# A change to a kernel

A Trainium2 kernel in raw Bass. Each change is traced through the code before it is run; then its result is given, and at the end why.

## The inputs

From the reference program:

~~~python
D_MODEL = 1024
BATCH = 1
SEQ = 512
DEPTH = 1
DEC_BATCH = 1
DEC_SEQ = 256
PAST_LEN = 128
DIL_PAIRS = ((128, 1), (512, 4), (2048, 16))
N_DIL_GROUPS = 3
A_HEADS_PER_GROUP = 4
A_HEADS = N_DIL_GROUPS * A_HEADS_PER_GROUP
A_HEAD_DIM = 64
A_QKV = A_HEADS * A_HEAD_DIM
A_OUT = A_HEADS_PER_GROUP * A_HEAD_DIM
Q_BLOCK = 128
NEG_INF = -1e30
N_REL_BUCKETS = 32
REL_MAX_DISTANCE = 1024
GLA_HEADS = 4
GLA_K_WIDTH = D_MODEL // 2
GLA_V_WIDTH = D_MODEL
GLA_DK = GLA_K_WIDTH // GLA_HEADS
GLA_DV = GLA_V_WIDTH // GLA_HEADS
GATE_RANK = 16
GATE_TAU = 16.0
GLA_CHUNK = 64
N_GROUPS = 4
EXPERTS_PER_GROUP = 8
N_EXPERTS = N_GROUPS * EXPERTS_PER_GROUP
EXPERT_FF = 256
TOP_K_INNER = 2
EPS = 1e-6
SPLITS = (A_QKV, A_QKV, A_QKV, GLA_K_WIDTH, GLA_K_WIDTH, GLA_V_WIDTH, GLA_V_WIDTH, GATE_RANK, GATE_RANK, D_MODEL, D_MODEL)
IN_WIDTH = sum(SPLITS)
kernel_name = 'hybrid_dilated_gla_hmoe_encoder'
_drawn_inputs = setup_inputs
def setup_inputs(seed: int = 0) -> dict:
    key = jax.random.key(seed)
    ks = jax.random.split(key, 24)
    nrm = lambda k, shape, s: jax.random.normal(k, shape, jnp.float32) * s
    L = DEPTH
    return {
        'x_prompt': nrm(ks[0], (BATCH, SEQ, D_MODEL), 1.0),
        'x_sample': nrm(ks[1], (DEC_BATCH, DEC_SEQ, D_MODEL), 1.0),
        'norm_mix': 1.0 + nrm(ks[2], (L, D_MODEL), 0.02),
        'w_in': nrm(ks[3], (L, D_MODEL, IN_WIDTH), D_MODEL ** -0.5),
        'rel_bias': nrm(ks[4], (N_REL_BUCKETS, A_HEADS), 0.5),
        'w_gate_f': nrm(ks[5], (L, GATE_RANK, GLA_K_WIDTH), GATE_RANK ** -0.5),
        'b_gate_f': nrm(ks[6], (L, GLA_K_WIDTH), 0.1),
        'w_gate_b': nrm(ks[7], (L, GATE_RANK, GLA_K_WIDTH), GATE_RANK ** -0.5),
        'b_gate_b': nrm(ks[8], (L, GLA_K_WIDTH), 0.1),
        'gla_norm': 1.0 + nrm(ks[9], (L, GLA_DV), 0.02),
        'w_proj_a': nrm(ks[10], (L, A_OUT, D_MODEL), A_OUT ** -0.5),
        'w_proj_b': nrm(ks[11], (L, GLA_V_WIDTH, D_MODEL), GLA_V_WIDTH ** -0.5),
        'w_out': nrm(ks[12], (L, D_MODEL, D_MODEL), D_MODEL ** -0.5),
        'norm_moe': 1.0 + nrm(ks[13], (L, D_MODEL), 0.02),
        'w_router_group': nrm(ks[14], (L, D_MODEL, N_GROUPS), D_MODEL ** -0.5),
        'b_router_group': nrm(ks[15], (L, N_GROUPS), 0.01),
        'w_router_expert': nrm(ks[16], (L, D_MODEL, N_EXPERTS), D_MODEL ** -0.5),
        'b_router_expert': nrm(ks[17], (L, N_EXPERTS), 0.01),
        'w_exp_gate': nrm(ks[18], (L, N_EXPERTS, D_MODEL, EXPERT_FF), D_MODEL ** -0.5),
        'w_exp_up': nrm(ks[19], (L, N_EXPERTS, D_MODEL, EXPERT_FF), D_MODEL ** -0.5),
        'w_exp_down': nrm(ks[20], (L, N_EXPERTS, EXPERT_FF, D_MODEL), EXPERT_FF ** -0.5),
        'norm_final': 1.0 + nrm(ks[21], (D_MODEL,), 0.02),
    }
def setup_inputs(seed=0):
    import zlib
    import numpy as np
    out = dict(_drawn_inputs(seed))
    spreads = {}
    factors = {'gla_norm': 3.179,
     'b_router_group': 53.866,
     'b_router_expert': 10.261,
     'norm_final': 7.541}
    for name, (base, spread) in spreads.items():
        noise = np.random.default_rng([zlib.crc32(name.encode()), seed]).standard_normal(out[name].shape)
        drawn = base * np.exp(spread * noise) if base else spread * noise
        out[name] = __import__('jax').numpy.asarray(drawn.astype(out[name].dtype))
    for name, factor in factors.items():
        out[name] = (out[name] * factor).astype(out[name].dtype)
    return out
~~~

## The kernel

This version passes the check below. Parts that the changes do not touch are left out, as marked.

~~~python
from contextlib import ExitStack
import concourse.bass as bass
from concourse import mybir
F32, F32R, I32, U32 = mybir.dt.float32, mybir.dt.float32r, mybir.dt.int32, mybir.dt.uint32
ALU = mybir.AluOpType
ACT = mybir.ActivationFunctionType
AX = mybir.AxisListType
P = 128
D = 1024
KD = D // P
S_PROMPT, S_SAMPLE = 512, 256
T = S_PROMPT + S_SAMPLE
NT = T // P
HALF = T // 2
SEQS = ((0, S_PROMPT // P), (S_PROMPT // P, S_SAMPLE // P))
NG = 3
AH = 4
HD = 64
AW = AH * HD
GH = 4
DK, DV = 128, 256
CH = 64
NCH = T // CH
RANK = 16
G2, G3 = 2 * RANK, 6 * RANK
NE, NGRP, EPG, FF = 32, 4, 8, 256
NR = NGRP + NE
WRING = 3
SGR = 4
OVER = 11
SLOTS = NE + OVER
OEVEN = OVER + OVER % 2
NEG = -1e30
EPS = 1e-6
NBK = 32
VEC = 3 * P
NV = 1 + 2 * (NG - 1)
ROW = AW + 2 * AH
SKIP = 4096
C_QA, C_KA, C_VA = 0, 768, 1536
C_QB, C_KB, C_VB, C_OG = 2304, 2816, 3328, 4352
C_GATE = 5376
C_MA, C_MB = 5408, 6432
BANKS = 8
BEGUN, EARLY_K = 3, 6
WARM = 14
BT = 3
FILL = 36
GW = 256
class Jobs:
    def __init__(self):
        self.by, self.count = [], {"act": 0, "dve": 0}
        self.evac = []
    def new(self, engine):
        self.by.append(engine)
        self.count[engine] += 1
        self.evac.append(self.count[engine])
        return len(self.by) - 1
class Step:
    def __init__(self, kind=None, a=None, b=None, d=None, dest=None, first=None, g=None, h=None, half=None,
                 heads=None, i=None, k=None, ktiles=None, lo=None, n=None, nc=None, q=None, s=None, t=None,
                 u=None, width=None):
        self.kind, self.a, self.b, self.d, self.dest, self.first, self.g = kind, a, b, d, dest, first, g
        self.h, self.half, self.heads, self.i, self.k, self.ktiles, self.lo = h, half, heads, i, k, ktiles, lo
        self.n, self.nc, self.q, self.s, self.t, self.u, self.width = n, nc, q, s, t, u, width
        self.job = self.sc = self.pt = self.pv = self.hi = self.prev = self.seq = None
        self.which = {"kind": kind, "a": a, "d": d, "dest": dest, "first": first, "h": h, "i": i, "s": s}
def interleave(a, b):
    out, j = [], 0
    for i, s in enumerate(a):
        out.append(s)
        while j < len(b) and (j + 1) * len(a) <= (i + 1) * len(b) + len(b) - 1 and j * len(a) < (i + 1) * len(b):
            out.append(b[j])
            j += 1
    return out + b[j:]
def plan():
    steps = []
    S = Step
    def groups():
        g = []
        for a in range(NG):
            g += [("q", a), ("k", a), ("v", a)]
        g += [("gate", 0)]
        for h in range(GH):
            g += [("qkb", h), ("vb", h)]
        g += [("og", h) for h in range(GH)]
        for m in range(4):
            g += [("ma", m), ("mb", m), ("pa", m), ("pb", m)]
        g += [("out", m) for m in range(4)]
        return g
# ... lines 91 to 120 left out
    def units(a):
        u = []
        for first, n in SEQS:
            for t in range(n):
                i = first + t
                if a == 0:
                    lo, hi = (P // 2 if t == 0 else 0), (3 * P // 2 if t == n - 1 else 2 * P)
                    ktiles = [x for x in (i - 1, i, i + 1) if first <= x < first + n]
                    u += [S(a=a, i=i, heads=[h], lo=lo, width=hi - lo, ktiles=ktiles, first=first) for h in range(AH)]
                else:
                    u += [S(a=a, i=i, heads=[h, h + 2], lo=0, width=P, ktiles=[i], first=i) for h in range(2)]
        return u
# ... lines 133 to 170 left out
    def heavy(h):
        r = [S(kind="kot", h=h, q=q) for q in range(3)]
        for first, n in SEQS:
            nc_ = 2 * n
            r += [S(kind="state", h=h, first=first, nc=nc_, t=t, d=d) for t in range(nc_ - 1) for d in range(2)]
            for t in range(n + 1):
                if t < n:
                    r.append(S(kind="intra", h=h, i=first + t, first=first, n=n))
                if t:
                    r.append(S(kind="o", h=h, i=first + t - 1, first=first, n=n))
        return r
# ... lines 182 to 193 left out
            steps.append(S(kind="decay2", h=h + 1))
            steps += proj("qkb", h + 2) if h + 2 < GH else proj("og", 0)
        else:
            og = proj("og", 1)
            steps += r[0:3] + og[0:1] + interleave(r[3:], og[1:])
    steps.append(S(kind="gstat"))
    obT = lambda h: [S(kind="obT", h=h, i=i) for i in range(NT)]
    for h in (2, 3):
        r = proj("og", h)
        for i in range(NT):
            steps += [r[i], S(kind="ob", h=h, i=i)]
            if i % 2:
                steps.append(S(kind="ob", h=0, i=3 * (h - 2) + i // 2))
        steps += r[NT:]
    steps += interleave([S(kind="ob", h=1, i=i) for i in range(NT)] + obT(0) + obT(1) + obT(2) + obT(3), proj("ma", 0) + proj("mb", 0))
    for m in range(4):
        for name in ("ma", "mb", "pa", "pb") if m else ("pa", "pb"):
            r = proj(name, m)
            if m == 3 and name == "pb":
                r = r[0:4] + [S(kind="mixT", k=k) for k in range(KD - 2, KD)] + r[4:]
            steps += r
            if m == 3 and name == "mb":
                steps += [S(kind="mixT", k=k) for k in range(KD - 2)]
    steps += [S(kind="ts_begin", g=gnum["out", 0], i=i, dest=("out", 0)) for i in range(BEGUN)]
    steps += proj("out", 0) + proj("out", 1)
    r2, r3 = proj("out", 2), proj("out", 3)
    one = lambda kind, i: [S(kind=kind, i=i)]
    h2T = lambda i: [S(kind="h2T", i=i, half=h) for h in range(2)]
    normed = lambda i: one("norm2", i) + one("h2", i)
    steps += r2[0:2] + r3[0:1] + normed(0) + r3[1:2] + normed(1)
    steps += h2T(0) + r2[2:3] + one("router", 0) + h2T(1) + r3[2:3] + normed(2) + one("router", 1)
    steps += r2[3:4] + h2T(2) + r3[3:4] + normed(3) + one("router", 2) + one("route", 0)
    steps += r2[4:5] + h2T(3) + r3[4:5] + one("norm2", 4) + one("router", 3) + one("rank", 0)
    steps += r2[5:6] + h2T(4) + r3[5:6] + one("h2", 4) + normed(5) + one("router", 4) + h2T(5)
    steps += [S(kind="table_begin")] + one("router", 5) + one("route", 1) + one("rank", 1) + [S(kind="table")]
    jobs = Jobs()
    act_evacuates = {"q", "k", "v", "qkb", "vb", "og", "ma", "mb"}
    last_of_group = {}
    for s in steps:
        if s.kind in ("ws", "ts"):
            s.job = jobs.new("act" if s.dest[0] in act_evacuates else "dve")
            last_of_group[s.g] = s.job
        elif s.kind in ("vec", "pv", "z", "kot", "h2T"):
            s.job = jobs.new("act")
        elif s.kind in ("hT", "sc", "oaT", "state", "intra", "o", "obT", "router", "rank", "table"):
            s.job = jobs.new("dve")
        elif s.kind == "pt":
            s.job = jobs.new("act" if s.u.n % 2 else "dve")
        if s.kind == "sc":
            s.u.sc = s.job
        elif s.kind == "pt":
            s.u.pt = s.job
        elif s.kind == "pv":
            s.u.pv = s.job
    for s in steps:
        if s.kind == "ts_begin":
            s.job = [x for x in steps if x.kind == "ts" and x.dest == s.dest and x.i == s.i][0].job
        elif s.kind == "table_begin":
            s.job = [x for x in steps if x.kind == "table"][0].job
    n = 0
    for s in steps:
        if s.kind in ("hT", "oaT", "obT"):
            n += 1
            s.hi = n
    for s in steps:
        if s.kind == "vst":
            s.seq = 2 * (NT * (s.a - 1) + s.i) + s.half
# ... lines 261 to 272 left out
def build(nc, A, outs):
    steps, glist, gnum, units, jobs, last_of_group = plan()
    NU = len(units)
# ... lines 276 to 281 left out
    with ctx:
        BASE = 16512
        KB = 1024
        def at(name, shape, dtype, kb):
            off = BASE + int(kb * KB)
            size = 4
            for x in shape[1:]:
                size *= x
            assert off + size <= 229344, (name, off + size)
            return nc.alloc_sbuf_tensor_at(name, shape, dtype, offset=off)
        small = [0]
        def const(name, shape, dtype=F32):
            t = at(name, shape, dtype, small[0] / KB)
            size = 4
            for x in shape[1:]:
                size *= x
            small[0] += -(-size // 32) * 32
            assert small[0] <= 8 * KB, small[0]
            return t
# ... lines 301 to 366 left out
        junk2 = at("junk2", [P, D], F32, 112)
        h2 = at("h2", [P, NT, D], F32, 168)
        g_moe = at("g_moe", [P, D], F32, 192)
        h2T = at("h2T", [P, 2, KD, P], F32, 104)
        wr = at("wr", [P, KD, NR], F32, 204)
        r_bias = at("r_bias", [P, NR], F32, 205.5)
        g_rows = at("g_rows", [P, KD], F32, 205.75)
        route_kb = [136.0]
        def route(name, shape, dtype=F32):
            t = at(name, shape, dtype, route_kb[0])
            size = 4
            for x in shape[1:]:
                size *= x
            route_kb[0] += -(-size // 32) * 32 / KB
            return t
# ... lines 382 to 408 left out
        before = route("before", [P, NT + 1, NE])
# ... lines 410 to 436 left out
        KHALF = KD // 2
        SHARES = ("front", "back", "down")
# ... lines 439 to 441 left out
        m_x = at("m_x", [P, 2, D], F32, 128)
        m_y = at("m_y", [P, 2, D], F32, 164)
        m_xT_hi = at("m_xT_hi", [P, 2, KD, P], F32R, 172)
        m_xT_lo = at("m_xT_lo", [P, 2, KD, P], F32R, 180)
# ... lines 446 to 453 left out
        psum = [ctx.enter_context(nc.psum_tensor(f"bank{b}", [P, 512], F32)) for b in range(BANKS)]
        bank = lambda job: psum[job % BANKS]
        vec_d = nc.dram_tensor("vec_d", (NV * AH, VEC), F32, kind="Internal").ap()
        rep_d = nc.dram_tensor("rep_d", (NV * AH * P, VEC), F32, kind="Internal").ap()
        att_d = nc.dram_tensor("att_d", (2 * T, ROW), F32, kind="Internal").ap()
        h2_d = nc.dram_tensor("h2_d", (T, D), F32, kind="Internal").ap()
        y_d = nc.dram_tensor("y_d", (2 * T, D), F32, kind="Internal").ap()
        def sem(name):
            return ctx.enter_context(nc.semaphore(name))
# ... lines 463 to 482 left out
        x1_in = [sem(f"x1_in{i}") for i in range(NT)]
        sq2, var2, std2, h2_done, h2_out = sem("sq2"), sem("var2"), sem("std2"), sem("h2_done"), sem("h2_out")
        act_chain, dve_chain, pool_chain, pe_chain = sem("act_chain"), sem("dve_chain"), sem("pool_chain"), sem("pe_chain")
        rconst, route_neg, route_exp, route_neg2, route_exp2 = (
# ... lines 487 to 496 left out
        y_mm, y_done = sem("y_mm"), sem("y_done")
        y_out = [sem("y_out0"), sem("y_out1")]
        results_in, y_copied = sem("results_in"), sem("y_copied")
        x_ready, y_ready, x_first = sem("x_ready"), sem("y_ready"), sem("x_first")
# ... lines 501 to 505 left out
        B_XT, B_GU, B_AT, B_Y = (0, 1), (2, 3), (4, 7), (5, 6)
        LOOPED = 4
        FIRST, TURN = 2, 2 * WRING
        def first_tiles(eng_fori, body):
            def one(e):
                body(e, e % 2, e // 2, e % WRING, e // WRING)
            for e in range(FIRST):
                one(e)
            with eng_fori(0, LOOPED) as turn:
                for c in range(FIRST, FIRST + TURN):
                    body(turn * TURN + c, c % 2, turn * WRING + c // 2, c % WRING, turn * 2 + c // WRING)
            for e in range(FIRST + LOOPED * TURN, NE):
                one(e)
        def later(r, u, n):
            return (r + n) % WRING, u + (r + n) // WRING
        def ahead(e, n):
            return not isinstance(e, int) or e + n < NE
        def first(e):
            return isinstance(e, int) and e == 0
        def beyond(eng, body):
            eng.wait_ge(over_done, 1)
            n_over = eng.value_load(over_row[0:1, OVER:OVER + 1], min_val=0, max_val=OVER)
            with eng.Fori(0, OVER) as j:
                with eng.If(n_over > j):
                    body(j + NE, j, j + NE // 2, j + (NE - 1) // WRING + 1)
            return n_over
        seen = {}
        def need(who, eng, s, value):
            if seen.get((eng, s.name), 0) < value:
                seen[eng, s.name] = value
                who.wait_ge(s, value)
        counts = {"act": 0, "dve": 0, "pool": 0}
        chains = {"act": act_chain, "dve": dve_chain, "pool": pool_chain}
        def evac_done(who, eng, job):
            by = jobs.by[job]
            need(who, eng, act_evac if by == "act" else dve_evac, jobs.evac[job])
        def evac_sem(job):
            return act_evac if jobs.by[job] == "act" else dve_evac
        MAX, SUM = slice(AW, AW + AH), slice(AW + AH, ROW)
        def by_class(dst, src, half):
            parts = []
            for first, n in SEQS:
                lo, hi = max(first * P, half * HALF), min((first + n) * P, (half + 1) * HALF)
                if lo < hi:
                    u0, cnt = (lo - first * P) // n, (hi - lo) // n
                    d = dst[:, first * P:(first + n) * P].rearrange("p (r u) -> p r u", r=n)
                    parts.append((d[:, :, u0:u0 + cnt],
                                  src[:, lo - half * HALF:hi - half * HALF].rearrange("p (u r) -> p r u", r=n)))
            return parts
        def class_tokens(x, s):
            first, n = SEQS[0] if s.i < SEQS[1][0] else SEQS[1]
            ks = slice(KD // 2 * s.half, KD // 2 * (s.half + 1))
            return x[:, ks, first * P:(first + n) * P].rearrange("p k (u r) -> p k r u", r=n)[:, :, s.i - first, :].bitcast(F32)
        v_tiles = [s.job for s in steps if s.kind == "ts" and s.dest[0] == "v" and s.dest[1]]
        def stage_free(who, eng, s):
            if s.seq >= 2 and s.half == 0:
                need(who, eng, v_half, s.seq // 2)
            elif s.seq >= 2:
                need(who, eng, mm, v_tiles[s.seq // 2 - 1] + 1)
        def x_rows(i):
            if i < S_PROMPT // P:
                return A["x_prompt"][0, i * P:(i + 1) * P, :]
            i -= S_PROMPT // P
            return A["x_sample"][0, i * P:(i + 1) * P, :]
        def bcast(ap1d, n):
            return bass.AP(ap1d.tensor, ap1d.offset, [[0, P], [1, n]])
# ... lines 572 to 589 left out
        def group_shape(g):
            name, _ = glist[g]
            return (2 if name == "pa" else KD), (G3 if name == "gate" else GW)
        def dve_splits(g):
            return g == 0 or glist[g - 1][0] == "pa" or g > gnum["out", 0]
        block = ctx.enter_context(nc.Block())
        @block.sync
        def _(sp):
            E_ = "sp"
            def load_group(g):
                for src, kb, c0, n in group_parts(g):
                    sp.dma_start(raw[:, g % 2, 0:kb, c0:c0 + n],
                                 src.rearrange("(k p) n -> p k n", p=P)).then_inc(raw_in[g % 2], 16)
# ... lines 603 to 611 left out
            def replicate_vectors():
                need(sp, E_, act_evac, jobs.evac[find(kind="vec")[-1].job])
                sp.dma_start(vec_d.rearrange("(a h) n -> h a n", a=NV), vecs[:, :, :]).then_inc(vec_out, 16)
                sp.wait_ge(vec_out, 16)
                sp.dma_start(bass.AP(rep_d.tensor, 0, [[P * VEC, NV * AH], [VEC, P], [1, VEC]]),
                             bass.AP(vec_d.tensor, 0, [[VEC, NV * AH], [0, P], [1, VEC]])).then_inc(rep_out, 16)
            def bias_tables():
                sp.wait_ge(rep_out, 16)
                for v in range(NV):
                    out, width = (table[0][:, :, :], 2 * P) if v == 0 else (table[1 + (v - 1) // 2][:, (v - 1) % 2, :, :], P)
                    sp.dma_start(out, bass.AP(rep_d.tensor, v * AH * P * VEC + P - 1,
                                              [[VEC - 1, P], [P * VEC, AH], [1, width]])).then_inc(table_in, 16)
                for d, name in enumerate(("b_gate_f", "b_gate_b")):
                    sp.dma_start(gate_bias[:, d, :], A[name][0].rearrange("(h p) -> p h", p=P),
                                 allow_slow_non_contiguous=True).then_inc(small_in, 16)
# ... lines 627 to 641 left out
                    first, n = SEQS[0] if s.i < SEQS[1][0] else SEQS[1]
                    row = (a - 1) * T + first * P + s.i - first
                    sp.dma_start(bass.AP(att_d.tensor, row * ROW, [[n * ROW, P], [1, ROW]]),
                                 o_att[:, s.i, a, :]).then_inc(att_out[a - 1], 16)
                    back = {(2, 0): 1, (2, NT - 1): 2}.get((a, s.i))
                    if back:
                        sp.wait_ge(att_out[back - 1], 16 * NT)
                        sp.dma_start(o_att[:, :, back, :],
                                     bass.AP(att_d.tensor, (back - 1) * T * ROW, [[ROW, P], [P * ROW, NT], [1, ROW]]))\
                          .then_inc(att_in[back - 1], 16)
                if s.kind == "ts" and s.dest == ("out", 0) and s.i == 0:
                    evac_done(sp, E_, last_pb)
                    for i in range(NT):
                        sp.dma_start(x1[:, i, :], x_rows(i)).then_inc(x1_in[i], 16)
                    sp.dma_start(g_moe[:, :], bcast(A["norm_moe"], D)).then_inc(moe_in, 16)
                    sp.dma_start(wr[:, :, 0:NGRP], A["w_router_group"][0].rearrange("(k p) n -> p k n", p=P)).then_inc(moe_in, 16)
                    sp.dma_start(wr[:, :, NGRP:NR], A["w_router_expert"][0].rearrange("(k p) n -> p k n", p=P)).then_inc(moe_in, 16)
                    sp.dma_start(g_rows[:, :], A["norm_moe"].rearrange("o (k p) -> p (o k)", p=P),
                                 allow_slow_non_contiguous=True).then_inc(moe_in, 16)
                    sp.dma_start(r_bias[:, 0:NGRP], bcast(A["b_router_group"], NGRP)).then_inc(moe_in, 16)
                    sp.dma_start(r_bias[:, NGRP:NR], bcast(A["b_router_expert"], NE)).then_inc(moe_in, 16)
            src = {"gate": A["w_exp_gate"][0].rearrange("e (p k) n -> p e k n", p=P),
                   "up": A["w_exp_up"][0].rearrange("e (p k) n -> p e k n", p=P),
                   "down": A["w_exp_down"][0].rearrange("e (k p) n -> p e k n", p=P)}
            def load(which, expert, e, r):
                for x in which:
                    if not (isinstance(e, int) and e < WRING):
                        sp.wait_ge(y_mm if x == "down" else gu_mm, e - WRING + 1 if r is not None else e)
                    slot = r or 0
                    sp.dma_start(m_raw[x][slot], src[x][:, bass.ds(expert, 1), :, :].rearrange("p e k n -> p (e k) n"))\
                      .then_inc(w_arrived[x][slot], 16)
            need(sp, E_, mm, last_out + 1)
            load(kinds, 0, 0, 0)
            sp.wait_ge(h2_out, 16 * NT)
            load(kinds, 1, 1, 1)
            sp.wait_ge(mm, len(jobs.by))
            evac_done(sp, E_, find(kind="table")[0].job)
            sp.dma_start(g_fin[:, :], bcast(A["norm_final"], D)).then_inc(gfin_in, 16)
            sp.wait_ge(x_gathered[0], 16)
            load(kinds[0:2], 2, 2, 2)
            sp.wait_ge(over_mm, 1)
            def tile(e, p, k, r, u):
                if ahead(e, WRING):
                    load(kinds[0:2], e + WRING, e + WRING, r)
                if ahead(e, WRING - 1):
                    load(kinds[2:3], e + WRING - 1, e + WRING - 1, later(r, u, WRING - 1)[0])
            first_tiles(sp.Fori, tile)
            def beyond_tile(e, j, k, u):
                expert = sp.value_load(over_row[0:1, bass.ds(j, 1)], min_val=0, max_val=NE - 1)
                load(kinds, expert, e, None)
            beyond(sp, beyond_tile)
            sp.wait_ge(results_in, 1)
            for i in range(NT):
                for j in range(2):
                    sp.dma_start(y_pair[:, i, j, :], y_d[j * T + i * P:j * T + (i + 1) * P, :]).then_inc(pair_in[i], 16)
            for i in range(NT):
                sp.wait_ge(fin_done, i + 1)
                out, r = (outs[0], i) if i < S_PROMPT // P else (outs[1], i - S_PROMPT // P)
                sp.dma_start(out[0, r * P:(r + 1) * P, :], y_fin[:, i, :]).then_inc(out_done, 16)
            sp.wait_ge(out_done, 16 * NT)
        @block.gpsimd
        def _(pool):
            E_ = "pool"
            def link(ins):
                counts["pool"] += 1
                ins.then_inc(pool_chain, 1)
                pool.wait_ge(pool_chain, counts["pool"])
# ... lines 709 to 727 left out
            for s in steps:
# ... lines 729 to 773 left out
                elif s.kind == "norm2" and s.i == 0:
                    need(pool, E_, wlo_done, gs[0])
                    need(pool, E_, mlo_done, KD)
                    link(pool.memset(m_x[:, :, :], 0.0))
                    link(pool.memset(ones[:, :], 1.0))
                    link(pool.memset(earlier[:, :], 1.0))
                    link(pool.affine_select(out=earlier[:, :], in_=earlier[:, :], compare_op=ALU.is_ge, fill=0.0,
                                            base=-1, pattern=[[1, P]], channel_multiplier=-1))
                    link(pool.iota(iota_row[:, :], pattern=[[1, P]], base=0, channel_multiplier=0,
                                   allow_small_or_imprecise_dtypes=True))
                    link(pool.iota(iota_xy[:, :, :, 0], pattern=[[P, NT], [0, 2]], base=1, channel_multiplier=1,
                                   allow_small_or_imprecise_dtypes=True))
                    pool.iota(iota_xy[:, :, :, 1], pattern=[[P, NT], [T, 2]], base=1, channel_multiplier=1,
                              allow_small_or_imprecise_dtypes=True).then_inc(rconst, 1)
                    pool.wait_ge(rconst, 1)
                elif s.kind == "h2T" and s.half == 0:
                    need(pool, E_, h2_done, s.i + 1)
                    pool.dma_start(h2_d[s.i * P:(s.i + 1) * P, :], h2[:, s.i, :]).then_inc(h2_out, 16)
            def take_idx(e, p, ring):
                pool.wait_ge(xt_mm, e + (1 - ring))
                pool.tensor_copy(x_idx[:, p:p + 1], slot_xy[:, 0, bass.ds(e, 1)]).then_inc(x_copied, 1)
                pool.wait_ge(x_copied, e - 1)
                pool.sem_inc(x_ready, 1)
            def gather(p):
                pool.indirect_dma_start(m_x[:, p, :], None, h2_d,
                                        bass.IndirectOffsetOnAxis(ap=x_idx[:, p:p + 1].bitcast(U32), axis=0),
                                        bounds_check=T - 1, oob_is_err=False).then_inc(x_gathered[p], 16)
            def scatter(e, p, k):
                if not (isinstance(k, int) and k == 0):
                    pool.wait_ge(y_out[p], k * 16)
                pool.tensor_copy(y_idx[:, p:p + 1], slot_xy[:, 1, bass.ds(e, 1)]).then_inc(y_copied, 1)
                pool.wait_ge(y_copied, e + 1)
                pool.wait_ge(y_done, e + 1)
                pool.sem_inc(y_ready, 1)
                pool.indirect_dma_start(y_d, bass.IndirectOffsetOnAxis(ap=y_idx[:, p:p + 1].bitcast(U32), axis=0),
                                        m_y[:, p, :], None, bounds_check=2 * T - 1, oob_is_err=False).then_inc(y_out[p], 16)
            pool.wait_ge(h2_out, 16 * NT)
            pool.wait_ge(x_first, 1)
            for e in range(2):
                pool.sem_inc(x_ready, 1)
                gather(e)
            evac_done(pool, E_, find(kind="table")[0].job)
            for e in range(2, 4):
                take_idx(e, e % 2, 2)
                gather(e % 2)
            def tile(e, p, k, r, u):
                if ahead(e, 4):
                    take_idx(e + 4, p, 2)
                    gather(p)
                scatter(e, p, k)
            first_tiles(pool.Fori, tile)
            pool.wait_ge(over_evac, 1)
            def beyond_tile(e, j, k, u):
                take_idx(e, 0, 1)
                gather(0)
                scatter(e, 0, k)
            n_over = beyond(pool, beyond_tile)
            pool.wait_ge(y_out[0], (n_over + NE // 2) * 16)
            pool.wait_ge(y_out[1], NE // 2 * 16)
            pool.sem_inc(results_in, 1)
        @block.scalar
        def _(act):
            E_ = "act"
            def mark(ins):
                counts["act"] += 1
                ins.then_inc(act_chain, 1)
            def settle():
                need(act, E_, act_chain, counts["act"])
            def hi_weights(x, e, p, ring, r, u):
                for loaded in kinds[0:2] if x == "front" else kinds[2:3] if x == "down" else ():
                    act.wait_ge(w_arrived[loaded][r], u * 16 + 16)
                if not (isinstance(e, int) and e < ring):
                    act.wait_ge(y_mm if x == "down" else gu_mm, e + (1 - ring))
                act.activation(m_hi[x][:, p], m_raw[x][r], ACT.Copy).then_inc(w_hi_done[x], 1)
            for s in steps:
# ... lines 849 to 1002 left out
                elif k == "norm2":
# ... lines 1004 to 1008 left out
                    act.activation(std[:, i:i + 1], rstd[:, i:i + 1], ACT.Sqrt).then_inc(std2, 1)
                elif k == "h2T":
                    need(act, E_, mm, s.job + 1)
                    act.activation(h2T[:, s.i % 2, 4 * s.half:4 * s.half + 4, :],
                                   bank(s.job)[:, :].rearrange("p (k t) -> p k t", t=P), ACT.Copy).then_inc(act_evac, 1)
                elif k == "route" and s.i == 1:
# ... lines 1015 to 1020 left out
            def hi_x(e, p, ring):
                act.wait_ge(xt_mm, e + 1)
                if not (isinstance(e, int) and e < ring):
                    act.wait_ge(gu_mm, e + (1 - ring))
                for half in range(2):
                    ins = act.activation(m_xT_hi[:, p, 4 * half:4 * half + 4, :],
                                         psum[B_XT[half]][:, :].rearrange("p (k t) -> p k t", t=P), ACT.Copy)
                ins.then_inc(xt_hi, 1)
            def silu(e, p, ring):
                act.wait_ge(gu_mm, e + 1)
                if not (isinstance(e, int) and e < ring):
                    act.wait_ge(a_done, e + (1 - ring))
                act.activation(m_sil[:, p, :], psum[B_GU[p]][:, 0:FF], ACT.Silu).then_inc(silu_done, 1)
            def hi_a(e, p, ring):
                act.wait_ge(at_mm, e + 1)
                if not (isinstance(e, int) and e < ring):
                    act.wait_ge(y_mm, e + (1 - ring))
                act.activation(m_aT_hi[:, p, :, :], psum[B_AT[p]][:, 0:2 * P].rearrange("p (k t) -> p k t", t=P), ACT.Copy)\
                   .then_inc(at_hi, 1)
            def result(e, p, k):
                act.wait_ge(y_mm, e + 1)
                if not (isinstance(k, int) and k == 0):
                    act.wait_ge(y_out[p], k * 16)
                for half in range(2):
                    ins = act.activation(m_y[:, p, half * 512:(half + 1) * 512], psum[B_Y[half]][:, :], ACT.Copy)
                ins.then_inc(y_done, 1)
            hi_x(0, 0, 2)
# ... lines 1048 to 1068 left out
            def beyond_tile(e, j, k, u):
                for x in SHARES:
                    hi_weights(x, e, 0, 1, 0, u)
                hi_x(e, 0, 1)
                silu(e, 0, 1)
                hi_a(e, 0, 1)
                result(e, 0, k)
# ... lines 1076 to 1082 left out
        def _(pe):
            E_ = "pe"
            def claim(s):
                if s.job >= BANKS:
                    evac_done(pe, E_, s.job - BANKS)
            def product3(out, pairs):
                n = len(pairs)
                for j, (l_hi, l_lo, r_hi, r_lo) in enumerate(pairs):
                    pe.matmul(out, l_hi, r_hi, start=j == 0, stop=False)
                    pe.matmul(out, l_hi, r_lo, start=False, stop=False)
                    ins = pe.matmul(out, l_lo, r_hi, start=False, stop=j == n - 1)
                return ins
            for s in steps:
                k = s.kind
                if k in ("w", "vst", "norm", "natural", "comb", "mix", "soft", "cumul", "decay", "decay2", "ob", "gstat", "mixT", "norm2", "h2", "route", "wgz", "wgd"):
                    continue
                claim(s)
# ... lines 1100 to 1114 left out
                elif k in ("ws", "ts", "ts_begin"):
# ... lines 1116 to 1136 left out
                    elif name == "v" and a:
                        for j in range(KD):
# ... lines 1139 to 1142 left out
                            l_hi, l_lo = vst_hi[:, half, jj, :], vst_lo[:, half, jj, :]
                            pe.matmul(b_[:, 0:GW], l_hi, w_hi[:, g % 2, j, :], start=j == 0, stop=False)
                            pe.matmul(b_[:, 0:GW], l_hi, w_lo[:, g % 2, j, :], start=False, stop=False)
                            ins = pe.matmul(b_[:, 0:GW], l_lo, w_hi[:, g % 2, j, :], start=False, stop=j == KD - 1)
                            if jj == KD // 2 - 1 and half == 0:
                                ins.then_inc(v_half, 1)
                    else:
# ... lines 1150 to 1152 left out
                        for j in ks:
                            if name == "out":
                                need(pe, E_, mlo_done, j + 1)
                            pe.matmul(b_[:, 0:GW], x_hi[:, j, tok], w_hi[:, g % 2, j, :], start=j == 0, stop=False)
                            pe.matmul(b_[:, 0:GW], x_hi[:, j, tok], w_lo[:, g % 2, j, :], start=False, stop=False)
                            ins = pe.matmul(b_[:, 0:GW], x_lo[:, j, tok], w_hi[:, g % 2, j, :], start=False, stop=j == kb - 1)
                        if k == "ts_begin":
                            continue
# ... lines 1161 to 1216 left out
                elif k == "o":
# ... lines 1218 to 1223 left out
                    for half in range(2):
# ... lines 1225 to 1228 left out
                        if c < nch - 1:
                            parts.append((half, q_in[:, 1, tok], st[:, 1, nch - 2 - c, :]))
                    pe.matmul(b_[:, 0:DV], ptg[:, it.seq % 2, :], vb[s.h % 2][:, s.i, :], start=True, stop=False,
                              skip_group_check=True)
                    for j, (half, l, r) in enumerate(parts):
                        ins = pe.matmul(b_[half * CH:(half + 1) * CH, 0:DV], l, r, start=False,
                                        stop=j == len(parts) - 1, skip_group_check=True)
                elif k == "obT":
                    need(pe, E_, ob_done, find(kind="ob", h=0, i=s.i)[0].seq + 1 if s.h == 0 else GH * NT)
                    for c in range(2):
                        x = s.h * DV + c * P
                        ins = pe.transpose(b_[:, c * P:(c + 1) * P], o_gla[:, s.i, x:x + P], ident[:, :])
                elif k == "h2T":
                    evac_done(pe, E_, find(kind="ts", dest=("out", 3), i=s.i)[0].job)
                    for c in range(4):
                        ins = pe.transpose(b_[:, c * P:(c + 1) * P],
                                           x1[:, s.i, (4 * s.half + c) * P:(4 * s.half + c + 1) * P], ident[:, :])
                elif k == "router":
                    need(pe, E_, wr_done, 1)
                    evac_done(pe, E_, find(kind="h2T", i=s.i)[-1].job)
                    for j in range(KD):
                        ins = pe.matmul(b_[:, 0:NR], h2T[:, s.i % 2, j, :], wr[:, j, :], start=j == 0, stop=j == KD - 1)
                elif k == "rank":
                    need(pe, E_, hot_done, s.i + 1)
                    sl = slice(BT * s.i, BT * s.i + BT)
                    pe.matmul(b_[:, 0:BT * NE], ones[:, :], before[:, sl, :], start=True, stop=False)
                    ins = pe.matmul(b_[:, 0:BT * NE], earlier[:, :], both[:, sl, :], start=False, stop=True)
                    if s.i == 1:
                        ins = pe.matmul(b_[:, BT * NE:(BT + 1) * NE], ones[:, :], before[:, NT, :], start=True, stop=True)
# ... lines 1258 to 1265 left out
            def xt(e, p, k):
                pe.wait_ge(x_gathered[p], k * 16 + 16)
                if not (isinstance(e, int) and e == 0):
                    pe.wait_ge(xt_lo, e)
                for c in range(KD):
                    ins = pe.transpose(psum[B_XT[c // 4]][:, (c % 4) * P:(c % 4 + 1) * P], m_x[:, p, c * P:(c + 1) * P],
                                       ident[:, :])
                ins.then_inc(xt_mm, 1)
            def gate_up(x, e, p, r, ring):
# ... lines 1275 to 1280 left out
                for j in range(KHALF) if x == "front" else range(KHALF, KD):
                    pe.matmul(out, m_xT_hi[:, p, j, :], gu_hi[:, p, :, j, :], start=j == 0, stop=False)
                    pe.matmul(out, m_xT_lo[:, p, j, :], gu_hi[:, p, :, j, :], start=False, stop=False)
                    ins = pe.matmul(out, m_xT_hi[:, p, j, :], gu_lo[r][:, :, j, :], start=False, stop=j == KD - 1)
                if x == "back":
                    ins.then_inc(gu_mm, 1)
            def aT(e, p, ring):
                pe.wait_ge(a_done, e + 1)
                if not (isinstance(e, int) and e < ring):
                    pe.wait_ge(at_lo, e + (1 - ring))
                for c in range(2):
                    ins = pe.transpose(psum[B_AT[p]][:, c * P:(c + 1) * P], m_a[:, p, c * P:(c + 1) * P], ident[:, :])
                ins.then_inc(at_mm, 1)
# ... lines 1294 to 1307 left out
            need(pe, E_, act_evac, jobs.count["act"])
            for _ in range(FILL):
                pe.transpose(psum[B_AT[1]][:, 0:P], ident[:, :], ident[:, :])
            xt(0, 0, 0)
# ... lines 1312 to 1319 left out
            def tile(e, p, k, r, u):
                if ahead(e, 1):
                    gate_up("front", e + 1, 1 - p, later(r, u, 1)[0], 2)
                aT(e, p, 2)
                if ahead(e, 2):
                    xt(e + 2, p, k + 1)
                if ahead(e, 1):
                    gate_up("back", e + 1, 1 - p, later(r, u, 1)[0], 2)
                down(e, p, r)
            first_tiles(pe.Fori, tile)
            def beyond_tile(e, j, k, u):
                xt(e, 0, k)
                gate_up("front", e, 0, 0, 1)
                gate_up("back", e, 0, 0, 1)
                aT(e, 0, 1)
                down(e, 0, 0)
            beyond(pe, beyond_tile)
        @block.vector
        def _(dve):
            E_ = "dve"
            def mark(ins):
                counts["dve"] += 1
                ins.then_inc(dve_chain, 1)
            def settle():
                need(dve, E_, dve_chain, counts["dve"])
            def link(ins):
                mark(ins)
                settle()
# ... lines 1348 to 1356 left out
            for s in steps:
# ... lines 1358 to 1366 left out
                if k in ("ts_begin", "table_begin"):
                    continue
                if s.job is not None:
                    if jobs.by[s.job] != "dve":
                        continue
# ... lines 1372 to 1415 left out
                elif k in ("ws", "ts"):
# ... lines 1417 to 1422 left out
                    elif name == "pb":
# ... lines 1424 to 1427 left out
                        dve.tensor_tensor(mixf[:, 2 * a + s.b, tok], sga[:, s.b, tok], sgb[:, s.b, tok],
                                          ALU.add).then_inc(dve_evac, 1)
                    else:
                        cols = slice(a * GW, (a + 1) * GW)
                        need(dve, E_, x1_in[s.i], 16)
                        dve.tensor_tensor(x1[:, s.i, cols], x1[:, s.i, cols], b_[:, 0:GW], ALU.add).then_inc(dve_evac, 1)
                elif k == "sc":
                    u = s.u
# ... lines 1436 to 1439 left out
                    for hh, h in enumerate(u.heads):
# ... lines 1441 to 1443 left out
                        ins = dve.tensor_tensor_reduce(out=sc[:, u.n % 3, cols], in0=b_[:, cols],
                                                       in1=bias, scale=1.0, scalar=-3e38, op0=ALU.add, op1=ALU.max,
                                                       accum_out=o_att[:, u.i, u.a, AW + h:AW + h + 1])
                    ins.then_inc(dve_evac, 1)
                    need(dve, E_, dve_evac, jobs.evac[s.job])
                    hs = slice(u.heads[0], u.heads[-1] + 1, 2)
                    dve.tensor_scalar(nmx[:, u.i, u.a, hs], o_att[:, u.i, u.a, MAX][:, hs], -1.0, None,
                                      ALU.mult).then_inc(neg_max, 1)
                elif k == "pt":
# ... lines 1453 to 1475 left out
                elif k == "mix":
# ... lines 1477 to 1484 left out
                    link(dve.tensor_tensor(o0, o0, o1, ALU.add))
                    dve.tensor_tensor(o0, o0, o2, ALU.add).then_inc(oa_done, 1)
                elif k == "cumul":
                    h = s.h
# ... lines 1489 to 1492 left out
                    for d in range(2):
                        x = zt[:, d, :] if d == 0 else zt[:, d, ::-1]
                        dve.tensor_tensor_scan(x, scan_mask[:, :], x, 0.0, ALU.mult, ALU.add).then_inc(cum, 1)
                elif k == "decay2":
                    h = s.h
# ... lines 1498 to 1515 left out
                elif k == "state":
# ... lines 1517 to 1520 left out
                    else:
                        need(dve, E_, dve_evac, jobs.evac[s.prev])
                        dve.scalar_tensor_tensor(st[:, s.d, s.t, :], st[:, s.d, s.t - 1, :], dec[:, s.h % 2, s.d, c:c + 1],
                                                 b_[:, 0:DV], ALU.mult, ALU.add).then_inc(dve_evac, 1)
                elif k == "intra":
                    need(dve, E_, mm, s.job + 1)
# ... lines 1527 to 1532 left out
                elif k == "gstat":
                    need(dve, E_, gla_sq, NT * GH)
                    dve.tensor_scalar(grstd[:, :, :], gss[:, :, :], 1.0 / DV, EPS, ALU.mult, ALU.add).then_inc(gvar, 1)
                    need(dve, E_, gstd_done, 1)
                    link(dve.reciprocal(grstd[:, :, :], gstd[:, :, :]))
                    need(dve, E_, ggla_in, 16)
                elif k == "norm2":
                    i = s.i
                    need(dve, E_, sq2, i + 1)
                    dve.tensor_scalar(rstd[:, i:i + 1], ss[:, i:i + 1], 1.0 / D, EPS, ALU.mult, ALU.add).then_inc(var2, 1)
                    need(dve, E_, std2, i + 1)
                    link(dve.reciprocal(rstd[:, i:i + 1], std[:, i:i + 1]))
# ... lines 1545 to 1554 left out
                elif k == "router":
# ... lines 1556 to 1561 left out
                    dve.scalar_tensor_tensor(l_exp[:, i, :], b_[:, NGRP:NR], rstd[:, i:i + 1], r_bias[:, NGRP:NR],
                                             ALU.mult, ALU.add).then_inc(dve_evac, 1)
                elif k == "route":
                    b, some = s.i, range(BT * s.i, BT * s.i + BT)
# ... lines 1566 to 1611 left out
                elif k == "table":
                    need(dve, E_, mm, s.job + 1)
                    link(dve.tensor_scalar(tab0[:, :, 0:NE], halves(b_, NE), 0.0, float(SKIP), ALU.is_equal, ALU.mult))
                    dve.scalar_tensor_tensor(x_idx[:, :], b_[:, 0:2], -1.0, tab0[:, 0, 0:2], ALU.add, ALU.add).then_inc(x_first, 1)
                    dve.scalar_tensor_tensor(slot_xy[:, :, 0:NE], halves(b_, NE), -1.0, tab0[:, :, 0:NE], ALU.add, ALU.add)\
                       .then_inc(dve_evac, 1)
# ... lines 1618 to 1647 left out
            def overflow_table():
                dve.wait_ge(over_mm, 1)
                b_ = psum[B_Y[0]]
                link(dve.tensor_scalar(tab0[:, :, 0:OEVEN], halves(b_, OEVEN), 0.0, float(SKIP), ALU.is_equal, ALU.mult))
                dve.scalar_tensor_tensor(slot_xy[:, :, NE:SLOTS], halves(b_, OEVEN)[:, :, 0:OVER], -1.0, tab0[:, :, 0:OVER],
                                         ALU.add, ALU.add).then_inc(over_evac, 1)
            def gates_in():
                dve.tensor_tensor(ex[:, :, :], l_grp[:, :, :], top[:, :, 0:1].broadcast_to([P, NT, 8]),
                                  ALU.subtract).then_inc(route_neg, 1)
                dve.tensor_tensor(ratio[:, :], top2[:, :, 1], top2[:, :, 0], ALU.subtract).then_inc(route_neg2, 1)
            def gates():
                dve.wait_ge(route_exp, 1)
                link(dve.tensor_reduce(p_grp[:, :], ex[:, :, :], AX.X, ALU.add))
                link(dve.reciprocal(p_grp[:, :], p_grp[:, :]))
                dve.wait_ge(route_exp2, 1)
                link(dve.tensor_scalar(g_at[:, :], ratio[:, :], 1.0, None, ALU.add))
                link(dve.reciprocal(g_at[:, :], g_at[:, :]))
                link(dve.tensor_tensor(pair_w[:, :, 0], g_at[:, :], p_grp[:, :], ALU.mult))
                link(dve.tensor_tensor(pair_w[:, :, 1], pair_w[:, :, 0], ratio[:, :], ALU.mult))
            def lo_weights(x, e, p, r):
                dve.wait_ge(w_hi_done[x], e + 1)
                dve.tensor_tensor(m_lo[x][r], m_raw[x][r], m_hi[x][:, p].bitcast(F32),
                                  ALU.subtract).then_inc(w_lo_done[x], 1)
            def lo_x(e, p):
                dve.wait_ge(xt_hi, e + 1)
                for half in range(2):
                    ins = dve.tensor_tensor(m_xT_lo[:, p, 4 * half:4 * half + 4, :],
                                            psum[B_XT[half]][:, :].rearrange("p (k t) -> p k t", t=P),
                                            m_xT_hi[:, p, 4 * half:4 * half + 4, :].bitcast(F32), ALU.subtract)
                ins.then_inc(xt_lo, 1)
            def gated(e, p, ring):
                dve.wait_ge(silu_done, e + 1)
                if not (isinstance(e, int) and e < ring):
                    dve.wait_ge(at_mm, e + (1 - ring))
                dve.tensor_tensor(m_a[:, p, :], m_sil[:, p, :], psum[B_GU[p]][:, FF:2 * FF], ALU.mult).then_inc(a_done, 1)
            def lo_a(e, p):
                dve.wait_ge(at_hi, e + 1)
                dve.tensor_tensor(m_aT_lo[:, p, :, :], psum[B_AT[p]][:, 0:2 * P].rearrange("p (k t) -> p k t", t=P),
                                  m_aT_hi[:, p, :, :].bitcast(F32), ALU.subtract).then_inc(at_lo, 1)
# ... lines 1687 to 1696 left out
            def tile(e, p, k, r, u):
                gated(e, p, 2)
                lo_weights("down", e, p, r)
                if ahead(e, 2):
                    lo_weights("front", e + 2, p, later(r, u, 2)[0])
                lo_a(e, p)
                if ahead(e, 2):
                    lo_x(e + 2, p)
                    lo_weights("back", e + 2, p, later(r, u, 2)[0])
            first_tiles(dve.Fori, tile)
            def beyond_tile(e, j, k, u):
                for x in SHARES:
                    lo_weights(x, e, 0, 0)
                lo_x(e, 0)
                gated(e, 0, 1)
                lo_a(e, 0)
# ... lines 1713 to 1751 left out
INPUTS = ["x_prompt", "x_sample", "norm_mix", "w_in", "rel_bias", "w_gate_f", "b_gate_f", "w_gate_b", "b_gate_b",
          "gla_norm", "w_proj_a", "w_proj_b", "w_out", "norm_moe", "w_router_group", "b_router_group",
          "w_router_expert", "b_router_expert", "w_exp_gate", "w_exp_up", "w_exp_down", "norm_final"]
def kernel(**inputs):
# ... lines 1756 to 1761 left out
    A = {name: nc.dram_tensor(f"in_{name}", a.shape, mybir.dt.from_np(a.dtype), kind="ExternalInput").ap()
         for name, a in arrays.items()}
    outs = [nc.dram_tensor(f"y_{name}", (1, rows, D), F32, kind="ExternalOutput").ap()
# ... lines 1765 to 1769 left out
~~~

## The check

Each version is built for the chip and then run in the instruction-level simulator with its race detector on. The run must end, and the outputs must be finite and agree with the reference within bounds. A version can fail by a data race, a semaphore race, a deadlock, NaN or inf, wrong values, a read of memory that it has not written, or a refusal by the build. The simulator fills memory that was never written with NaN and refuses most reads of bytes that still belong to an earlier tile.

## Change 1, to the kernel above

~~~diff
--- before.py
+++ after.py
@@ -806,7 +806,7 @@
                 pool.wait_ge(y_done, e + 1)
                 pool.sem_inc(y_ready, 1)
                 pool.indirect_dma_start(y_d, bass.IndirectOffsetOnAxis(ap=y_idx[:, p:p + 1].bitcast(U32), axis=0),
-                                        m_y[:, p, :], None, bounds_check=2 * T - 1, oob_is_err=False).then_inc(y_out[p], 16)
+                                        m_y[:, p, :], None, bounds_check=2 * T - 1, oob_is_err=False, compute_op=ALU.add).then_inc(y_out[p], 16)
             pool.wait_ge(h2_out, 16 * NT)
             pool.wait_ge(x_first, 1)
             for e in range(2):
~~~

### Trace

1. The diff has one hunk, in `scatter` on the gpsimd queue. The indirect DMA from `m_y[:, p, :]` into `y_d`, indexed by `y_idx[:, p:p + 1]`, gains `compute_op=ALU.add`. Buffers touched: `y_d` (DRAM, `(2 * T, D)` = 1536 x 1024 F32, `kind="Internal"`), and `m_y` as source. The semaphore `y_out[p]` still rises by 16. No shape, index or wait is altered.

2. Is the operand legal? The Trainium skill's DMA page ties per-element accumulate during DMA to SWDGE, issued from GpSimd; this DMA is issued by `pool`. Source and destination are both F32, so no cast arises. The same page speaks of an "Indirect-DMA scatter (plain copy or accumulate-add)", so the form exists. Nothing printed suggests a refusal by the build.

3. What does the DMA now read? An accumulate reads the destination row of `y_d` and then writes the sum. So each of the 1536 rows must hold defined bytes before its first scatter. Who writes `y_d`? The printed accesses are: the allocation `y_d = nc.dram_tensor("y_d", (2 * T, D), F32, kind="Internal").ap()`, the scatter, and the final load `sp.dma_start(y_pair[:, i, j, :], y_d[j * T + i * P:...])`. No printed line zeroes it. The pool memset nearest in purpose is `link(pool.memset(m_x[:, :, :], 0.0))`, which fills the gather buffer in SBUF, not `y_d`.

4. Could a left-out line zero `y_d`? Before the change the scatter was a plain copy and every row that is loaded had to be written by it: each token has two chosen experts, `iota_xy[:, :, :, 1]` with pattern `[[P, NT], [T, 2]]`, base 1, gives row number t + 1 for the first choice and T + t + 1 for the second, and the table subtracts 1. That covers rows 0 to 1535 once each, so the passing code had no need of an initial fill. The left-out lines cannot be seen, but the design gives no reason for one there.

5. First trip, e = 0, p = 0, k = 0: `y_idx[:, 0:1]` is copied from `slot_xy[:, 1, 0]`; `pool.wait_ge(y_copied, 1)` and `pool.wait_ge(y_done, 1)` pass, `y_ready` rises, then the DMA issues. Valid slots name rows in 0..1535; empty slots hold 0 - 1 + 4096 = 4095, above `2 * T - 1` = 1535, and are skipped with `oob_is_err=False`. The valid rows have never been written, so the accumulate's read side fetches never-written DRAM, which the check fills with NaN. NaN + y = NaN lands in those rows, if the read is not itself refused.

6. Are duplicate or concurrent accesses a second fault? Within one DMA each valid index is a distinct (choice, token) row. Across e = 0 and e = 1, with p = 0 and p = 1, two DMAs can be in flight, since e = 1 waits on neither `y_out[0]` nor its data. Their rows are disjoint, as each row belongs to one expert slot. Thus the skill's warning about accumulates beside another access of the same bytes does not apply to real indices. Whether a race detector that takes an indirect destination as all of `y_d` would treat two read-modify-writes otherwise than two writes is not shown; the plain writes already overlapped in that sense.

7. Middle trip, e = 8, p = 0, k = 4: `y_out[0]` must reach 64, four earlier scatters on that parity, before `y_idx` is rewritten; the value is unchanged by the edit. The last trip of the tiles, e = 31, p = 1, k = 15, waits 240. The close, `pool.wait_ge(y_out[1], NE // 2 * 16)` = 256, is still met by 16 scatters. The overflow wait uses `n_over + 16`. No counting fault and no hang follows.

8. Reach of the bad values: after `results_in`, `sp` loads every row of `y_d` into `y_pair`, which feeds `y_fin` and the outputs. Every row was an accumulate over unwritten bytes, so NaN reaches every output row unless the read is stopped earlier.

9. Which name comes first? The root act is a read of never-written DRAM by the DMA at e = 0, certain on every schedule. The check says that memory never written is filled with NaN and states refusal for bytes of an earlier tile, though it also lists a read of memory that it has not written as a failure. `y_d` has no earlier tile. So the expected manifestation is NaN in the summed rows, seen at the first scatter or at its reload, with the unwritten-read label (G) the close alternative. The forecast is failure, by NaN.

Verdict before the run: it produces NaN or inf (chance of passing: 4 in 100).

### Result

The version produced NaN or inf.

~~~text
NonfiniteError: y_d has 131072 nan elements, 100%
~~~

## Trying a fix

Steps 3, 5 and 8 found it: `y_d` is never initialised, yet the accumulate reads it. The 131072 elements equal one 128 x 1024 block, all NaN. Twelve such blocks of zeros, copied from cleared `m_x`, must land before any gather or scatter.

~~~diff
--- before.py
+++ after.py
@@ -498,4 +498,5 @@
         y_out = [sem("y_out0"), sem("y_out1")]
         results_in, y_copied = sem("results_in"), sem("y_copied")
+        y_zeroed = sem("y_zeroed")
         x_ready, y_ready, x_first = sem("x_ready"), sem("y_ready"), sem("x_first")
         wr_done = sem("wr_done")
@@ -787,4 +788,6 @@
                               allow_small_or_imprecise_dtypes=True).then_inc(rconst, 1)
                     pool.wait_ge(rconst, 1)
+                    for n in range(2 * NT):
+                        pool.dma_start(y_d[n * P:(n + 1) * P, :], m_x[:, n % 2, :]).then_inc(y_zeroed, 16)
                 elif s.kind == "h2T" and s.half == 0:
                     need(pool, E_, h2_done, s.i + 1)
@@ -810,4 +813,5 @@
             pool.wait_ge(h2_out, 16 * NT)
             pool.wait_ge(x_first, 1)
+            pool.wait_ge(y_zeroed, 16 * 2 * NT)
             for e in range(2):
                 pool.sem_inc(x_ready, 1)
~~~

The memset of `m_x` is complete through `link` before the copies, and the wait for 192 orders all twelve before both the first gather into `m_x` and the first scatter. Each row then receives zero plus one addend. The risks are one more semaphore and a race that the NaN hid: accumulates of the two parities overlap in flight, although their rows are disjoint. That second risk weighs most, but a pass is likelier. Chance of passing: 77 in 100.

The patched version passed the check.

The patched version passed, and the check reported no race between the accumulates; it was not run on a chip. It cures the fault: every row starts at zero and the accumulate stays. The cause's "never initialised" was partly a guess at left-out lines. The first gather, which overwrites the source `m_x`, now waits for all twelve copies. No other printed place needs mending.

## Why change 1 failed

The deciding rule is on the Trainium skill's DMA page: an accumulating DMA reads its destination and writes it later. The plain scatter read no destination and wrote each row once, which protected these lines before the change. On a chip the old content of `y_d` would be added to every result, and no printed code of the failing version makes it zero, so the values would be harmed too (not run).

The trace in hindsight. Step 5 decided it, with "NaN + y = NaN". Recounting bears out 4095 for an empty slot against the bound 1535, the wait of 64 at e = 8, 240 at e = 31 and the final 256.

Step 4 rested partly on left-out lines and on a design guess that no initial fill exists; the NaN in `y_d`, and the pass of the patched version once zeros were written, bear it out. Step 9 left open "the first scatter or at its reload"; the message names `y_d`, and a load into `y_pair` reads 128 x 1024 elements of it, which points to the reload. Its doubt about an unwritten-read label is settled: the result was reported as NaN. Step 6 found no second fault, and the patched version, which keeps the overlapping accumulates, passed.

To carry over. When a scatter DMA is changed from copy to accumulate, find the write that gives every destination row its starting value before the first scatter; row indices that are unique and counts that are unchanged do not supply it.
